# A change to a kernel

A Trainium2 kernel in Tile. Each change is traced through the code before it is run; then its result is given, and at the end why.

## The inputs

From the reference program:

~~~python
D_MODEL = 1024
BATCH = 1
SEQ = 1024
DEPTH = 1
D_MIX = D_MODEL
D_CONV = D_MIX // 2
CONV_GROUPS = 8
D_GLA = D_MIX - D_CONV
GLA_HEADS = 4
HEAD_V = D_GLA // GLA_HEADS
HEAD_K = HEAD_V // 2
D_GLA_K = GLA_HEADS * HEAD_K
GATE_RANK = 16
GATE_NORMALIZER = 16.0
CHUNK = 64
D_FF = 2816
CONV_WIDTH = 3
EPS = 1e-6
SPLIT_SIZES = (D_CONV, D_CONV, D_CONV,
               D_GLA_K, D_GLA_K, D_GLA, D_GLA,
               GATE_RANK, GATE_RANK)
D_IN = sum(SPLIT_SIZES)
kernel_name = "hybrid_shortconv_gla_convffn_encoder"
_drawn_inputs = setup_inputs
def setup_inputs(seed: int = 0) -> dict:
    key = jax.random.key(seed)
    ks = jax.random.split(key, 20)
    f32 = jnp.float32
    nrm = lambda k, shape, scale: jax.random.normal(k, shape, f32) * scale
    gain = lambda k, shape: 1.0 + 0.05 * jax.random.normal(k, shape, f32)
    return {
        "x": jax.random.normal(ks[0], (BATCH, SEQ, D_MODEL), f32),
        "norm_mix_pre": gain(ks[1], (DEPTH, D_MODEL)),
        "norm_mix_post": gain(ks[2], (DEPTH, D_MODEL)),
        "norm_ffn_pre": gain(ks[3], (DEPTH, D_MODEL)),
        "norm_ffn_post": gain(ks[4], (DEPTH, D_MODEL)),
        "w_in": nrm(ks[5], (DEPTH, D_MODEL, D_IN), D_MODEL ** -0.5),
        "conv_a": nrm(ks[6], (DEPTH, CONV_WIDTH, D_CONV), CONV_WIDTH ** -0.5),
        "gate_up_fwd": nrm(ks[7], (DEPTH, GATE_RANK, D_GLA_K), GATE_RANK ** -0.5),
        "gate_bias_fwd": nrm(ks[8], (DEPTH, D_GLA_K), 0.1),
        "gate_up_bwd": nrm(ks[9], (DEPTH, GATE_RANK, D_GLA_K), GATE_RANK ** -0.5),
        "gate_bias_bwd": nrm(ks[10], (DEPTH, D_GLA_K), 0.1),
        "gla_head_norm": gain(ks[11], (DEPTH, HEAD_V)),
        "w_out": nrm(ks[12], (DEPTH, D_MIX, D_MODEL), D_MIX ** -0.5),
        "w_up": nrm(ks[13], (DEPTH, D_MODEL, 2 * D_FF), D_MODEL ** -0.5),
        "conv_ffn": nrm(ks[14], (DEPTH, CONV_WIDTH, 2 * D_FF), CONV_WIDTH ** -0.5),
        "w_down": nrm(ks[15], (DEPTH, D_FF, D_MODEL), D_FF ** -0.5),
    }
def setup_inputs(seed=0):
    import zlib
    import numpy as np
    out = dict(_drawn_inputs(seed))
    spreads = {}
    factors = {'gate_bias_fwd': 4.621, 'gate_bias_bwd': 4.306}
    for name, (base, spread) in spreads.items():
        noise = np.random.default_rng([zlib.crc32(name.encode()), seed]).standard_normal(out[name].shape)
        drawn = base * np.exp(spread * noise) if base else spread * noise
        out[name] = jnp.asarray(drawn.astype(out[name].dtype))
    for name, factor in factors.items():
        out[name] = (out[name] * factor).astype(out[name].dtype)
    return out
~~~

## The kernel

This version passes the check below. Parts that the changes do not touch are left out, as marked.

~~~python
from contextlib import ExitStack
import concourse.bass as bass
import concourse.tile as tile
from concourse import mybir
from concourse.masks import make_identity
from concourse._compat import with_exitstack
F32 = mybir.dt.float32
F32R = mybir.dt.float32r
I32 = mybir.dt.int32
AF = mybir.ActivationFunctionType
ALU = mybir.AluOpType
PSUM = bass.MemoryType.PSUM
DRAM = bass.MemoryType.DRAM
P = 128
D = 1024
L = 1024
KT = D // P
NT = L // P
HALF = 512
HEADS = 4
DK = 64
DV = 128
CH = 64
NC = L // CH
RANK = 16
FF = 2816
NFC = FF // P
EPS = 1e-6
O_GB, O_GC, O_GV, O_Q, O_K, O_V, O_GO, O_LR = 0, 512, 1024, 1536, 1792, 2048, 2560, 3072
VR = 544
VH = VR // 2
NQ = NFC // 2
NG = -(-NFC // 4)
N_IDLE = 26
# ... lines 35 to 55 left out
):
# ... lines 57 to 63 left out
    edge = ctx.enter_context(tc.tile_pool(name="edge", bufs=1, side="right"))
    edge.tile([P, 56], F32, tag="fill", name="fill_r")
    cpool = ctx.enter_context(tc.tile_pool(name="cpool", bufs=1))
    actp = ctx.enter_context(tc.tile_pool(name="actp", bufs=4))
    ypool = ctx.enter_context(tc.tile_pool(name="ypool", bufs=8))
    wpool = ctx.enter_context(tc.tile_pool(name="wpool", bufs=6))
    rawp = ctx.enter_context(tc.tile_pool(name="rawp", bufs=3))
    psp = ctx.enter_context(tc.tile_pool(name="psp", bufs=4, space=PSUM))
    dramp = ctx.enter_context(tc.tile_pool(name="dramp", bufs=8, space=DRAM))
    def ps_tile(name):
        return psp.tile([P, 1024], F32, tag="ps", name=name)
    def act_tile(name):
        return actp.tile([P, KT, HALF], F32R, tag="act", name=name)
    wu_d = dramp.tile([P, 4, 4, HALF], F32, tag="wud", name="wud", bufs=1)
    wu_p = {c: dramp.tile([P, 4, 4, P], F32, tag="wup", name=f"wup{c}", bufs=2) for c in (4, 5)}
    wd_d = [dramp.tile([P, 4, HALF], F32, tag="wdd", name=f"wdd{q}", bufs=NQ) for q in range(NQ)]
    def row_tile(name):
        return ypool.tile([P, D], F32, tag="y", name=name)
    def up_begin(k, tile, after):
        t = [tile(f"wu{k}{x}").rearrange("p (a n) -> p a n", a=2) for x in "gv"]
        for c, w in zip((0, FF), t):
            if after is not None:
                nc.gpsimd.tensor_copy(w[:, 0, 0:1], after)
            load = nc.gpsimd.dma_start(out=w, in_=w_up[:, k::4, c : c + HALF])
        loads.append(load)
        return t
    def block_sums(ag, av):
        nc.gpsimd.tensor_add(av[:, 1], av[:, 0], av[:, 1])
        nc.gpsimd.tensor_sub(av[:, 0], ag[:, 0], av[:, 0])
        nc.gpsimd.tensor_sub(ag[:, 0], av[:, 1], ag[:, 0])
        nc.gpsimd.tensor_sub(ag[:, 1], ag[:, 1], ag[:, 0])
    def up_end(k, ag, av):
        block_sums(ag, av)
        nc.gpsimd.dma_start(out=wu_d[:, 1:3, k, :], in_=av)
        nc.gpsimd.dma_start(out=wu_d[:, 0:4:3, k, :], in_=ag)
    def pair_begin(c, tile, after):
        t = [tile(f"wp{c}{x}") for x in "gv"]
        for o, w in zip((c, NFC + c), t):
            if after is not None:
                nc.gpsimd.tensor_copy(w[:, 0:1], after)
            v = w.rearrange("p (k n) -> p k n", n=P)
            for ks in (slice(0, 4), slice(4, KT)):
                load = nc.gpsimd.dma_start(out=v[:, ks], in_=w_up[:, ks, o * P : (o + 1) * P])
        loads.append(load)
        return [w.rearrange("p (a n) -> p a n", a=2) for w in t]
    def pair_end(c, ag, av):
        block_sums(ag, av)
        nc.gpsimd.dma_start(out=wu_p[c][:, 1:3].rearrange("p a k n -> p a (k n)"), in_=av)
        nc.gpsimd.dma_start(out=wu_p[c][:, 0:4:3].rearrange("p a k n -> p a (k n)"), in_=ag)
    def down_begin(q, tile, after):
        w1, w2 = (tile(f"wd{2 * q + i}r") for i in range(2))
        for i, w in enumerate((w1, w2)):
            if after is not None:
                nc.gpsimd.tensor_copy(w[:, 0:1], after)
            load = nc.gpsimd.dma_start(out=w, in_=w_down[(2 * q + i) * P : (2 * q + i + 1) * P, :])
        loads.append(load)
        return w1, w2
    def down_end(q, w1, w2):
        lo, hi = slice(0, HALF), slice(HALF, D)
        nc.gpsimd.tensor_sub(w1[:, lo], w1[:, hi], w1[:, lo])
        nc.gpsimd.tensor_sub(w1[:, hi], w2[:, hi], w1[:, hi])
        nc.gpsimd.tensor_sub(w2[:, hi], w2[:, hi], w1[:, lo])
        nc.gpsimd.tensor_sub(w2[:, lo], w2[:, lo], w2[:, hi])
        for i, w in enumerate((w1, w2)):
            nc.gpsimd.dma_start(out=wd_d[q][:, 2 * i : 2 * i + 2, :].rearrange("p a t -> p (a t)"), in_=w)
    def border_tile(name):
        return wpool.tile([P, D], F32R, tag="w", name=name).bitcast(F32)
    def late_tile(name):
        return sp.tile([P, D], F32, tag="r", name=name)
# ... lines 133 to 135 left out
    def side(tile=row_tile, after=None, ahead=0):
        if jobs:
            begin, end, i = jobs.pop(0)
            begun.append((end, i, begin(i, tile, after)))
        while len(begun) > ahead:
            end, i, t = begun.pop(0)
            with tc.issue_after(loads[-1].ins) if ahead else ExitStack():
                end(i, *t)
    NPB = 21
    eps = cpool.tile([P, 1], F32, tag="eps", name="eps")
    prm = cpool.tile([P, P + NPB], F32, tag="prm", name="prm")
    ident = cpool.tile([P, P], F32, tag="ident", name="ident")
    make_identity(nc, ident)
    nc.vector.memset(eps, EPS)
    small = ctx.enter_context(tc.tile_pool(name="small", bufs=4))
    small.tile([P, 32], F32, tag="fill", name="fill_l", bufs=1)
    pinned = [False]
    def keep(ins):
        return tc.keep_in_program_order(ins) if pinned[0] else ins
    def rstd_of(ss, width, rest=None):
        n = ss.shape[1]
        v = small.tile([P, n], F32, tag=f"rv{n}", name="rv", bufs=4 if n == 1 else 2)
        a = small.tile([P, n], F32, tag=f"rs{n}", name="rs", bufs=4 if n == 1 else 2)
        t = small.tile([P, n], F32, tag=f"rt{n}", name="rt", bufs=4 if n == 1 else 2)
        bias = eps[:, 0:1] if rest is None else rest
        keep(nc.scalar.activation(a, ss, AF.Ln, bias=bias, scale=1.0 / width))
        keep(nc.vector.tensor_scalar(v, ss, 1.0 / width, bias, op0=ALU.mult, op1=ALU.add))
        keep(nc.scalar.activation(a, a, AF.Exp, scale=-0.5))
        if n == 1:
            keep(nc.vector.scalar_tensor_tensor(t, a, v[:, 0:1], a, op0=ALU.mult, op1=ALU.mult))
        else:
            nc.vector.tensor_mul(t, a, a)
            nc.vector.tensor_mul(t, t, v)
        keep(nc.vector.tensor_scalar(t, t, -0.5, 1.5, op0=ALU.mult, op1=ALU.add))
        keep(nc.vector.tensor_mul(a, a, t))
        return a
    def gain_tile(pool, g, name, bufs):
        t = pool.tile([P, D], F32, tag=name, name=name, bufs=bufs)
        nc.sync.dma_start(out=t, in_=g[0:1, :].broadcast_to([P, D]))
        return t
    def split_weight(raw, shape, name, pool=None, tag="w"):
        pool = pool or wpool
        hi = pool.tile(shape, F32R, tag=tag, name=name + "h")
        lo = pool.tile(shape, F32R, tag=tag, name=name + "l")
        nc.scalar.copy(hi, raw)
        nc.vector.tensor_sub(lo, raw, hi.bitcast(F32))
        return hi, lo
    def load_cols(pieces, name):
        n = sum(w for _, _, w in pieces)
        raw = rawp.tile([P, KT, n], F32, tag="raw", name=name + "r")
        o = 0
        for src, c0, w in pieces:
            nc.sync.dma_start(out=raw[:, :, o : o + w], in_=src[:, :, c0 : c0 + w])
            o += w
        return split_weight(raw, [P, KT, n], name)
    def act_table(name):
        tc.keep_in_program_order(nc.scalar.preload_act_table_set(name))
    def feature_chunk_halves(w, act, name, apart=False):
        wh, wl = w
        ps = ps_tile(name)
# ... lines 196 to 207 left out
    between = []
    def feature_chunk(w, act, name):
        wh, wl = w
        ps = ps_tile(name)
        o = [ps[:, hf * HALF : (hf + 1) * HALF] for hf in range(2)]
        for k in range(KT):
            for a, wt in ((0, wh), (1, wh), (0, wl)):
                for hf in range(2):
                    nc.tensor.matmul(o[hf], wt[:, k, :], act[hf][a][:, k, :], start=(k == 0 and wt is wh and a == 0),
                                     stop=(k == KT - 1 and wt is wl))
            if between:
                between.pop(0)()
        return ps
# ... lines 221 to 238 left out
    def transpose_split(h, act, t, name, parts=1):
        for _ in transpose_steps(h, act, t, name, parts):
            pass
    hT = [(act_tile(f"hTh{i}"), act_tile(f"hTl{i}")) for i in range(2)]
    mix = ExitStack()
    gp = mix.enter_context(tc.tile_pool(name="gp", bufs=1))
    V = [gp.tile([P, HEADS * DV], F32, tag=f"V{t}", name=f"V{t}") for t in range(NT)]
    lrT = gp.tile([96, L], F32R, tag="lrT", name="lrT")
    up96 = gp.tile([96, HEADS, P], F32R, tag="up96", name="up96")
    gates = ExitStack()
    tp = gates.enter_context(tc.tile_pool(name="tp", bufs=1, side="right"))
    yT = [None] * KT
    def split(hi, lo, src):
        nc.scalar.copy(hi, src)
        nc.vector.tensor_sub(lo, src, hi.bitcast(F32))
    def product(o, a, b, start):
        (ah, al), (bh, bl) = a, b
        for k in range(4):
            for q, (w, m) in enumerate(((ah, bh), (ah, bl), (al, bh))):
                nc.tensor.matmul(o, w[:, k, :], m[:, k, :], start=start and k == 0 and q == 0, stop=k == 3 and q == 2,
                                 skip_group_check=True)
    def bank(name):
        return ps_tile(name)[:, 0:HALF]
    g_sums = [None] * 4
    g_last = [None] * 2
    def gate_sums(i, ps):
        sl = slice(i * P, (i + 1) * P)
        if i % 2 == 0:
            g_last[i // 2] = row_tile(f"gl{i}").rearrange("p (i k t) -> p i k t", i=2, t=P)
        last = g_last[i // 2][:, i % 2]
        g_sums[i] = row_tile(f"gs{i}").rearrange("p (k t) -> p k t", t=P)
        t3, t2 = g_sums[i][:, 0:4], g_sums[i][:, 4:8]
        nc.scalar.copy(last, ps[:, 4:8, :])
        nc.vector.tensor_sub(t3, last, ps[:, 0:4, :])
        nc.vector.tensor_add(t2, t3, hT[0][0][:, 0:4, sl].bitcast(F32))
        nc.vector.tensor_add(t2, t2, hT[0][1][:, 0:4, sl].bitcast(F32))
    def gate_sum_1(i):
        last = g_last[i // 2][:, i % 2]
        nc.vector.tensor_sub(last, last, g_sums[i][:, 4:8])
        return last
    def gate_sum_4(i):
        sl = slice(i * P, (i + 1) * P)
        t4 = g_sums[i][:, 4:8]
        nc.gpsimd.tensor_sub(t4, hT[0][0][:, 4:8, sl].bitcast(F32), t4)
        nc.gpsimd.tensor_add(t4, t4, hT[0][1][:, 4:8, sl].bitcast(F32))
        return t4
    def gate_block(pool, n, src):
        v = pool.tile([P, KT, HALF], F32R, tag="t", name=f"gt{n}").rearrange("p (a k) t -> p a k t", a=2)
        for i in range(4):
            sl = slice(i * P, (i + 1) * P)
            split(v[:, 0, :, sl], v[:, 1, :, sl], src(i))
        return v[:, 0], v[:, 1]
    def gate_load(c):
        raw = rawp.tile([P, KT, P], F32, tag="raw", name=f"go{c}r")
        nc.sync.dma_start(out=raw, in_=w_in[:, :, O_GO + c * P : O_GO + (c + 1) * P])
        return raw
    def gate_operand(raw, shape, name):
        h, l = (wpool.tile(shape, F32R, tag="w", name=f"{name}{x}") for x in "hl")
        split(h, l, raw)
        return h, l
    def gate_weights(p, rg):
        h, l = gate_operand(rg, [P, KT, P], f"go{p}")
        return (h[:, 0:4], l[:, 0:4]), (h[:, 4:8], l[:, 4:8])
    def gate_tiles(p, names):
        return [wpool.tile([P, KT, P], F32R, tag="w", name=f"gs{p}{x}") for x in names]
    def gate_sums_w(rg, rv, w):
        split(w[:, 0], w[:, 1], rv[:, 4:8])
        block_sums(*(r.rearrange("p (a k) n -> p a (k n)", a=2) for r in (rg, rv)))
        return {"a22": (w[:, 0], w[:, 1])}
    def gate_operands(s, rg, rv, tiles):
        for raw, (h, l), names in zip((rg, rv), tiles, (("s2", "s4"), ("s3", "s1"))):
            split(h, l, raw)
            for a, name in enumerate(names):
                s[name] = h[:, 4 * a : 4 * a + 4], l[:, 4 * a : 4 * a + 4]
    act_table("natural_log_exp_and_others")
    with ExitStack() as n1:
        np_ = n1.enter_context(tc.tile_pool(name="np", bufs=2))
        xts = [np_.tile([P, D], F32, tag="x", name=f"x{t}", bufs=4) for t in range(NT)]
        lr96 = np_.tile([P, NT, 96], F32R, tag="lr96", name="lr96", bufs=1)
        def load_x(t):
            nc.sync.dma_start(out=xts[t], in_=x[t * P : (t + 1) * P, :])
        def load_vr(i):
            pool = rawp if i < 3 else np_
            raw = pool.tile([P, 2, VR], F32, tag="raw", name=f"vr{i}r", bufs=3 if i < 3 else 1)
            nc.sync.dma_start(out=raw[:, :, 0:512], in_=w_in[:, 2 * i : 2 * i + 2, O_V : O_V + 512])
            nc.sync.dma_start(out=raw[:, :, 512:VR], in_=w_in[:, 2 * i : 2 * i + 2, O_LR : O_LR + 32])
            return raw
# ... lines 326 to 332 left out
        stk = np_.tile([P, 2, P], F32, tag="stk", name="stk", bufs=1)
# ... lines 334 to 341 left out
        def vr_tiles(i):
            pool = wpool if i < 3 else np_
            return [pool.tile([P, 2, VR], F32R, tag="w", name=f"vr{i}{c}") for c in "hl"]
        vrw = [vr_tiles(i) for i in range(4)]
        def split_hi(i):
            keep(nc.scalar.copy(vrw[i][0], vraw[i]))
        def split_lo(i):
            keep(nc.vector.tensor_sub(vrw[i][1], vraw[i], vrw[i][0].bitcast(F32)))
        def norm_stats(t):
            hs[t] = h = np_.tile([P, D], F32, tag="h", name=f"h{t}")
            ss = small.tile([P, 1], F32, tag="ss", name=f"ss{t}")
            keep(nc.scalar.activation(h, xts[t], AF.Square, accum_out=ss))
            return rstd_of(ss, D)
        def norm_scale(t, rs, parts=1):
            for i in range(parts):
                r = slice(i * D // parts, (i + 1) * D // parts)
                keep(nc.vector.scalar_tensor_tensor(hs[t][:, r], xts[t][:, r], rs[:, 0:1], g1[:, r],
                                                    op0=ALU.mult, op1=ALU.mult))
# ... lines 360 to 378 left out
        def take(it, n):
            for _ in range(n):
                next(it, None)
# ... lines 382 to 385 left out
        rs = norm_stats(0)
# ... lines 387 to 438 left out
        nc.tensor.transpose(pp[:, 0:P], stk[:, 0, :], ident)
        nc.tensor.transpose(pp[:, P : P + NPB], stk[0:NPB, 1, :], ident[0:NPB, 0:NPB])
        prm_in = nc.vector.tensor_copy(prm, pp[:, 0 : P + NPB])
        pt = ps_tile("plr")
        for t in range(NT):
            nc.tensor.transpose(pt[0:96, t * P : (t + 1) * P], lr96[:, t, :].bitcast(F32), ident)
        nc.vector.tensor_copy(lrT, pt[0:96, :])
        up_raw = np_.tile([32, HEADS, P], F32, tag="upraw", name="upraw", bufs=1)
        nc.gpsimd.memset(up_raw, 0.0)
        nc.sync.dma_start(out=up_raw[0:RANK, :, 0:DK], in_=gate_up_fwd[0].rearrange("r (h d) -> r h d", d=DK))
        nc.sync.dma_start(out=up_raw[RANK : 2 * RANK, :, DK:P], in_=gate_up_bwd[0].rearrange("r (h d) -> r h d", d=DK))
        with tc.issue_after(prm_in.ins):
            nc.vector.tensor_copy(up96[0:32], up_raw)
            nc.vector.tensor_copy(up96[32:64], up_raw)
            nc.vector.tensor_sub(up96[64:96], up_raw, up96[0:32].bitcast(F32))
    tp2 = gates.enter_context(tc.tile_pool(name="tp2", bufs=3, side="right"))
    for p in range(2):
        product(pa[p], a[p][1], b1[1], False)
    with tc.issue_after(copied.ins):
        qk0 = load_cols([(w_in, O_Q, DK), (w_in, O_K, DK)], "qk0")
    ps_qk0 = feature_chunk(qk0, hT, "pqk0")
    w = rawp.tile([P, 2, 4, P], F32R, tag="raw", name="gv0")
    t13, t24 = gate_tiles(0, ("3h", "3l")), gate_tiles(0, ("2h", "2l"))
    gs = [gate_sums_w(rg, rv, w)]
    gate_operands(gs[0], rg, rv, (t24, t13))
    gT[1] = gate_block(tp2, 1, lambda i: t1[i])
    lo, hi = slice(0, HALF), slice(HALF, L)
    cg = [row_tile(f"yT{4 + 2 * p}") for p in range(2)]
    for p in range(2):
        nc.scalar.copy(cg[p][:, lo], pa[p])
    gT[3] = gate_block(tp2, 3, lambda i: g_sums[i][:, 0:4])
    gT[4] = gate_block(tp2, 4, lambda i: t4[i])
    gT[5] = tuple(x[:, 4:8] for x in hT[1])
    for p in range(2):
        w = gs[p]
        pb, pc = bank(f"pgb{p}"), bank(f"pgc{p}")
        product(pb, w["s2"], gT[2], True)
        nc.vector.tensor_add(cg[p][:, hi], cv[p][:, lo], pb)
        product(pc, w["s1"], gT[1], True)
        added = nc.vector.tensor_add(cv[p][:, hi], cv[p][:, lo], pc)
        if p == 0:
            rg, rv = gate_load(2), gate_load(3)
            w1 = wpool.tile([P, 2, 4, P], F32R, tag="w", name="gv1")
            with tc.issue_after(added.ins):
                gs.append(gate_sums_w(rg, rv, w1))
        product(pb, w["s3"], gT[3], False)
        added = nc.vector.tensor_add(cv[p][:, hi], cv[p][:, hi], pb)
        if p == 0:
            tiles = gate_tiles(1, ("2h", "2l")), gate_tiles(1, ("3h", "3l"))
            with tc.issue_after(added.ins):
                gate_operands(gs[1], rg, rv, tiles)
        product(pc, w["s4"], gT[5], False)
        nc.vector.tensor_add(cg[p][:, hi], cg[p][:, hi], pc)
        product(pb, w["a22"], gT[4], False)
        nc.vector.tensor_add(cv[p][:, lo], cv[p][:, lo], pb)
        yT[4 + 2 * p], yT[5 + 2 * p] = cg[p], cv[p]
    gates.close()
    gp = mix.enter_context(tc.tile_pool(name="gp2", bufs=1))
    def ffn_tap(t, r):
        return prm[:, t * 44 + r : t * 44 + r + 1]
    def conv_tap(t, r):
        return prm[:, 132 + t * 4 + r : 132 + t * 4 + r + 1]
    g_head = prm[:, 144:145]
    def gate_bias(h):
        return prm[:, 145 + h : 146 + h]
    mask = gp.tile([P, 2, CH], I32, tag="mask", name="mask")
    rst = gp.tile([P, NC, CH], F32, tag="rst", name="rst")
    rstv = rst.rearrange("p c i -> p (c i)")
    Am = gp.tile([P, 2, HALF], F32, tag="Am", name="Am")
    nc.gpsimd.memset(rst, 1.0)
    nc.gpsimd.memset(rst[0:DK, :, 0:1], 0.0)
    nc.gpsimd.memset(rst[DK:P, :, CH - 1 : CH], 0.0)
    mtmp = Am.rearrange("p a i -> p (a i)")[:, 0 : 2 * CH].rearrange("p (a i) -> p a i", a=2)
    nc.gpsimd.memset(mtmp, 1.0)
    for hf in range(2):
        r = slice(hf * CH, (hf + 1) * CH)
        nc.gpsimd.affine_select(out=mtmp[r, 0, :], in_=mtmp[r, 0, :], pattern=[[1, CH]], base=0,
                                channel_multiplier=-1, compare_op=ALU.is_ge, fill=0.0)
        nc.gpsimd.affine_select(out=mtmp[r, 1, :], in_=mtmp[r, 1, :], pattern=[[-1, CH]], base=0,
                                channel_multiplier=1, compare_op=ALU.is_ge, fill=0.0)
    nc.vector.tensor_copy(mask, mtmp)
    nc.gpsimd.memset(Am, 0.0)
    units = ExitStack()
    mp = units.enter_context(tc.tile_pool(name="mp", bufs=1, side="right"))
    def unit(tag, name, dt=F32, bufs=1):
        return mp.tile([P, L], dt, tag=tag, name=name, bufs=bufs)
    S = mp.tile([P, NC, DV], F32, tag="S", name="S")
    nc.vector.memset(S[0:DK, 0, :], 0.0)
    nc.vector.memset(S[DK:P, NC - 1, :], 0.0)
    last_act = [None]
    left = []
    copied, gated = {}, [None]
    def gla_head(h):
        if h:
            w = load_cols([(w_in, O_Q + h * DK, DK), (w_in, O_K + h * DK, DK)], f"qk{h}")
            ps = feature_chunk(w, hT, f"pqk{h}")
        else:
            ps = ps_qk0
        qd = unit("qd", f"qd{h}", bufs=2)
        kd = unit("kd", f"kd{h}")
        nc.scalar.activation(qd[0:DK], ps[0:DK], AF.Copy, scale=DK ** -0.5)
        nc.scalar.activation(qd[DK:P], ps[0:DK], AF.Copy, scale=DK ** -0.5)
        nc.vector.tensor_copy(kd[0:DK], ps[DK:P])
        nc.scalar.copy(kd[DK:P], ps[DK:P])
        yield
        pg = ps_tile(f"pg{h}")
        for hf in range(2):
            nc.tensor.matmul(pg[:, hf * HALF : (hf + 1) * HALF], up96[:, h, :], lrT[:, hf * HALF : (hf + 1) * HALF],
                             start=True, stop=True)
        m = unit("m", f"m{h}")
        cum = unit("cum", f"cum{h}")
        with tc.issue_after(gated[0].ins) if h == 1 else ExitStack():
            nc.scalar.activation(cum, pg, AF.Abs, bias=gate_bias(h))
        nc.vector.tensor_scalar(m, pg, gate_bias(h), 0.0, op0=ALU.add, op1=ALU.min)
        nc.scalar.activation(cum, cum, AF.Exp, scale=-1.0)
        nc.scalar.activation(cum, cum, AF.Ln, bias=1.0)
        nc.vector.tensor_sub(m, m, cum)
        nc.vector.tensor_tensor_scan(cum[0:DK], rstv[0:DK], m[0:DK], 0.0, op0=ALU.mult, op1=ALU.add)
        nc.vector.tensor_tensor_scan(cum[DK:P, ::-1], rstv[DK:P, ::-1], m[DK:P, ::-1], 0.0, op0=ALU.mult, op1=ALU.add)
        cl = small.tile([P, NC], F32, tag="cl", name=f"cl{h}", bufs=2)
        dec = small.tile([P, NC], F32, tag="dec", name=f"dec{h}", bufs=2)
        cumv = cum.rearrange("p (c i) -> p c i", i=CH)
        nc.vector.tensor_copy(cl[0:DK], cumv[0:DK, :, CH - 1])
        nc.vector.tensor_copy(cl[DK:P], cumv[DK:P, :, 0])
        s = 1.0 / 16.0
        nc.scalar.activation(dec, cl, AF.Exp, scale=s)
        kin = unit("kin", f"kin{h}")
        nc.scalar.activation(m, cum, AF.Exp, scale=s)
        nc.scalar.activation(kin, cum, AF.Exp, scale=-s)
        nc.vector.tensor_sub(cumv, cl.unsqueeze(2).to_broadcast([P, NC, CH]), cumv)
        nc.scalar.activation(cum, cum, AF.Exp, scale=s)
        nc.vector.tensor_mul(qd, qd, m)
        nc.vector.tensor_mul(kin, kin, kd)
        nc.vector.tensor_mul(cum, cum, kd)
        yield
        A = gp.tile([P, HALF], F32, tag="A", name=f"A{h}")
        tiles = {}
        def decayed():
            pk = ps_tile(f"pko{h}")
            for t in range(NT):
                nc.tensor.transpose(pk[:, t * P : (t + 1) * P], cum[:, t * P : (t + 1) * P], ident)
            tiles["koT"] = unit("koT", f"koT{h}")
            copied[h] = nc.scalar.copy(tiles["koT"], pk)
        def scores(i):
            if i == 0:
                tiles["sc"] = ps_tile(f"sc{h}")
            sc = tiles["sc"]
            for c in range(4 * i, 4 * i + 4):
                r = slice((c % 2) * CH, (c % 2 + 1) * CH)
                tk = slice(c * CH, (c + 1) * CH)
                for d in range(2):
                    dr = slice(d * DK, (d + 1) * DK)
                    o0 = d * HALF + (c // 2) * CH
                    nc.tensor.matmul(sc[r, o0 : o0 + CH], kin[dr, tk], qd[dr, tk], start=True, stop=True)
            if i == 3:
                for d in range(2):
                    nc.vector.copy_predicated(
                        Am[:, d, :].rearrange("p (c i) -> p c i", i=CH),
                        mask[:, d : d + 1, :].to_broadcast([P, NC // 2, CH]),
                        sc[:, d * HALF : (d + 1) * HALF].rearrange("p (c i) -> p c i", i=CH))
                nc.vector.tensor_add(A, Am[:, 0, :], Am[:, 1, :])
        def states(i):
            b = i // 2
            if i % 2 == 0:
                tiles["kv"] = ps_tile(f"kv{h}_{b}")
            kv = tiles["kv"]
            for c8 in range(4 * (i % 2), 4 * (i % 2) + 4):
                t = b * 4 + c8 // 2
                par = c8 % 2
                r = slice(par * CH, (par + 1) * CH)
                o0 = par * HALF + (c8 // 2) * DV
                nc.tensor.matmul(kv[:, o0 : o0 + DV], tiles["koT"][r, t * P : (t + 1) * P], V[t][r, h * DV : (h + 1) * DV],
                                 start=True, stop=True)
            if i % 2 == 0:
                return
            kvv = kv.rearrange("p (a i d) -> p a i d", a=2, d=DV)
            for par in range(2):
                lo_c = b * 8 + par
                n = 4 if lo_c + 6 + 1 <= NC - 1 else 3
                nc.scalar.copy(S[0:DK, lo_c + 1 : lo_c + 1 + 2 * n - 1 : 2, :], kvv[0:DK, par, 0:n, :])
                i0 = 1 if lo_c == 0 else 0
                c0 = lo_c + 2 * i0
                n = 4 - i0
                last_act[0] = nc.scalar.copy(S[DK:P, c0 - 1 : c0 - 1 + 2 * n - 1 : 2, :], kvv[DK:P, par, i0:4, :])
            if b == 1:
                scan()
        def step_f(c):
            nc.vector.scalar_tensor_tensor(S[0:DK, c + 1, :], S[0:DK, c, :], dec[0:DK, c : c + 1], S[0:DK, c + 1, :],
                                           op0=ALU.mult, op1=ALU.add)
        def step_b(c):
            nc.vector.scalar_tensor_tensor(S[DK:P, c - 1, :], S[DK:P, c, :], dec[DK:P, c : c + 1], S[DK:P, c - 1, :],
                                           op0=ALU.mult, op1=ALU.add)
        def scan():
            for c in range(1, 8):
                step_f(c)
            for i in range(8, 15):
                step_b(NC + 6 - i)
                step_f(i)
            for c in range(7, 0, -1):
                step_b(c)
        def all_states():
            for step in left:
                step()
            left.clear()
            for i in range(4):
                states(i)
        between.extend((decayed, lambda: None, all_states, lambda: None, lambda: [scores(i) for i in range(4)]))
        yield
        po = ps_tile(f"po{h}")
        for inner in (True, False):
            for c in range(NC) if inner else (c for g in range(0, NC, 4) for c in (g, g + 2, g + 1, g + 3)):
                t, par = divmod(c, 2)
                o0 = par * HALF + t // 2 * DV
                o = po[t % 2 * CH : (t % 2 + 1) * CH, o0 : o0 + DV]
                if inner:
                    r = slice(par * CH, (par + 1) * CH)
                    nc.tensor.matmul(o, A[r, t * CH : (t + 1) * CH], V[t][r, h * DV : (h + 1) * DV],
                                     start=t < 2, stop=False, skip_group_check=True)
                else:
                    nc.tensor.matmul(o, qd[:, c * CH : (c + 1) * CH], S[:, c, :], start=False, stop=True,
                                     skip_group_check=True)
        on = unit("sq", f"on{h}")
        ov = on.rearrange("p (t d) -> p t d", d=DV)
        ss = small.tile([P, NT], F32, tag="ssh", name=f"ssh{h}", bufs=2)
        with tc.high_priority() if h == 0 else ExitStack():
            nc.scalar.activation(on, po, AF.Square)
            nc.vector.reduce_sum(out=ss, in_=ov, axis=mybir.AxisListType.X)
            rs = rstd_of(ss, DV)
            nc.vector.tensor_mul(ov, po.rearrange("p (t d) -> p t d", d=DV), rs.unsqueeze(2).to_broadcast([P, NT, DV]))
        yield
        def outputs():
            pt = ps_tile(f"pot{h}")
            ptv = pt.rearrange("p (a b c i) -> p a b c i", b=2, c=2, i=CH)
            for s in range(NT):
                nc.tensor.transpose(ptv[:, s % 4, :, s // 4, :], on[:, s * P : (s + 1) * P], ident)
            nc.vector.scalar_tensor_tensor(yT[4 + h], pt, g_head, yT[4 + h], op0=ALU.mult, op1=ALU.mult)
        if h + 1 < HEADS:
            left.append(outputs)
        else:
            outputs()
    def conv_tile(j, last):
        w = load_cols([(w_in, O_GC + j * P, P)], f"gc{j}")
        ps = feature_chunk(w, hT, f"pgc{j}")
        c = unit("cc", f"c{j}")
        nc.scalar.copy(c, ps)
        yield
        w = load_cols([(w_in, O_GV + j * P, P)], f"gv{j}")
        ps = feature_chunk(w, hT, f"pgv{j}")
        nc.vector.tensor_mul(c, c, ps)
        u = unit("cu", f"u{j}")
        nc.scalar.activation(u, c, AF.Copy, scale=conv_tap(1, j))
        nc.vector.scalar_tensor_tensor(u[:, 1:L], c[:, 0 : L - 1], conv_tap(0, j), u[:, 1:L], op0=ALU.mult, op1=ALU.add)
        nc.vector.scalar_tensor_tensor(u[:, 0 : L - 1], c[:, 1:L], conv_tap(2, j), u[:, 0 : L - 1],
                                       op0=ALU.mult, op1=ALU.add)
        yield
        w = load_cols([(w_in, O_GB + j * P, P)], f"gb{j}")
        yT[j] = ypool.tile([P, L], F32, tag="y", name=f"yT{j}")
        if last:
            pinned[0] = True
            for i, ps in enumerate(feature_chunk_halves(w, hT, f"pgb{j}", True)):
                if i % 2:
                    r = slice(i // 2 * HALF, (i // 2 + 1) * HALF)
                    nc.vector.tensor_mul(yT[j][:, r], u[:, r], ps[:, r])
            pinned[0] = False
        else:
            nc.vector.tensor_mul(yT[j], u, feature_chunk(w, hT, f"pgb{j}"))
    def conv_steps():
        for j in range(4):
            yield from conv_tile(j, j == 3)
            yield
    fill = conv_steps()
    gla = [gla_head(h) for h in range(HEADS)]
    for p in range(3):
        side(after=cg[1][:, HALF : HALF + 1], ahead=1)
    next(gla[0])
    next(gla[0])
    side()
    next(fill)
    next(gla[1])
    for h in range(HEADS):
        next(gla[h])
        next(fill)
        if h == 0:
            with tc.issue_after(copied[0].ins):
                for row in yT[4:]:
                    gated[0] = nc.scalar.activation(row, row, AF.Silu)
            act_table("natural_log_exp_and_others")
        if h + 1 < HEADS:
            next(gla[h + 1])
        next(fill)
        next(gla[h])
        if h + 2 < HEADS:
            next(gla[h + 2])
        else:
            next(fill, None)
        next(gla[h], None)
        if h < 2:
            side()
    for _ in fill:
# ... lines 738 to 740 left out
    w2p = ffn.enter_context(tc.tile_pool(name="w2p", bufs=4))
    def act2_tile(name, shape=(P, KT, HALF)):
        return act2.tile(list(shape), F32R, tag="act2", name=name)
    cvp = ffn.enter_context(tc.tile_pool(name="cvp", bufs=3))
    korder = [4, 5, 6, 7, 0, 1, 2, 3]
    def piece(tag, name):
        if tag in ("w", "r"):
            return (w2p if tag == "w" else cvp).tile([P, D], F32R, tag=tag, name=name)
        return unit(tag, name, F32R, 2 if tag == "qd" else 1)
    homes = [("qd", "kd"), ("m", "cum"), ("kin", "koT"), ("qd", "r"), ("r", "r"), ("S",), ("w", "sq"), ("cc", "cu")]
    wo = {}
    for k, home in zip(korder, homes):
        raw = rawp.tile([P, D], F32, tag="raw", name=f"wo{k}r")
        nc.sync.dma_start(out=raw, in_=w_out[k * P : (k + 1) * P, :])
        if len(home) == 1:
            both = mp.tile([P, 2, D], F32R, tag=home[0], name=f"wo{k}")
            wo[k] = both[:, 0, :], both[:, 1, :]
        else:
            wo[k] = tuple(piece(tag, f"wo{k}{c}") for tag, c in zip(home, "hl"))
        with tc.issue_after(last_act[0].ins):
            split(*wo[k], raw)
    yS = [(act_tile(f"yh{i}"), act_tile(f"yl{i}")) for i in range(2)]
    def split_y(hf):
        for k in korder:
            split(yS[hf][0][:, k, :], yS[hf][1][:, k, :], yT[k][:, hf * HALF : (hf + 1) * HALF])
    x2d = [dramp.tile([P, D], F32, tag="x2d", name=f"x2d{t}") for t in range(NT)]
    ep = ExitStack()
    op = ep.enter_context(tc.tile_pool(name="op", bufs=1))
    gpost = gain_tile(op, norm_mix_post, "gpost", 1)
    g2 = gain_tile(op, norm_ffn_pre, "g2", 1)
    hn = [None] * NT
    normed = [None] * NT
    def behind(t):
        stack = ExitStack()
        for ins in normed[t]:
            stack.enter_context(tc.issue_after(ins.ins))
        return stack
    def w_out_tile(t):
        x2 = row_tile(f"x2_{t}")
        nc.sync.dma_start(out=x2, in_=x[t * P : (t + 1) * P, :])
        ps = ps_tile(f"pw{t}")
        yh, yl = yS[t // 4]
        sl = slice((t % 4) * P, (t % 4 + 1) * P)
        for i, k in enumerate(korder):
            wh, wl = wo[k]
            for q, (a, w) in enumerate(((yh, wh), (yh, wl), (yl, wh))):
                for n in range(2):
                    ins = nc.tensor.matmul(ps[:, n * HALF : (n + 1) * HALF], a[:, k, sl], w[:, n * HALF : (n + 1) * HALF],
                                           start=(i == 0 and q == 0), stop=(i == KT - 1 and q == 2))
                    if t == 0:
# ... lines 791 to 793 left out
        ss = small.tile([P, 1], F32, tag="ss", name=f"ssy{t}")
        nc.scalar.activation(tmp, ps, AF.Square, accum_out=ss)
        rs = rstd_of(ss, D)
        nc.vector.scalar_tensor_tensor(tmp, ps, rs[:, 0:1], gpost, op0=ALU.mult, op1=ALU.mult)
        nc.vector.tensor_add(x2, tmp, x2)
        nc.sync.dma_start(out=x2d[t], in_=x2)
        ss = small.tile([P, 1], F32, tag="ss", name=f"ssx{t}")
        normed_a = nc.scalar.activation(tmp, x2, AF.Square, accum_out=ss)
        rs = rstd_of(ss, D)
        normed[t] = normed_a, nc.vector.scalar_tensor_tensor(tmp, x2, rs[:, 0:1], g2, op0=ALU.mult, op1=ALU.mult)
    b1 = []
    sums = [None] * 4
    b22 = [None] * 2
    def h2_transpose(t):
        ps = ps_tile(f"tx2_{t}").rearrange("p (k t) -> p k t", t=P)
        for k in range(KT):
            nc.tensor.transpose(ps[:, k, :], hn[t][:, k * P : (k + 1) * P], ident)
        i = t % 4
        sl = slice(i * P, (i + 1) * P)
        if t == 0:
            b1.extend((act_tile("b1h"), act_tile("b1l")))
# ... lines 815 to 820 left out
        sums[i] = row_tile(f"sums{i}").rearrange("p (k t) -> p k t", t=P)
# ... lines 822 to 840 left out
    def w_tile(name, shape):
        n_w[0] += 1
        pool = wpool if n_w[0] % 10 < 6 else w2p
        return pool.tile(shape, F32R, tag="w", name=name)
    def spare_tile(name):
        return w_tile(name, [P, D]).bitcast(F32)
    n_raw = [0]
    N_R = 2
    def raw_tile(shape, name, ring=2):
        n_raw[0] += 1
        if ring == 2 and n_raw[0] % 6 >= 3:
            return cvp.tile(shape, F32, tag="r", name=name)
        return rawp.tile(shape, F32, tag="raw", name=name)
    def load(shape, src, name, ring=2):
        raw = raw_tile(shape, name, ring)
        nc.sync.dma_start(out=raw, in_=src)
        return raw
    def load_gate(c, ring=2):
        return load([P, KT, P], w_up[:, :, c * P : (c + 1) * P], f"ug{c}r", ring)
    def split_gate(c, rg):
        h, l = (w_tile(f"ug{c}{x}", [P, KT, P]) for x in "hl")
        split(h, l, rg)
        return (h[:, 0:4], l[:, 0:4]), (h[:, 4:8], l[:, 4:8])
    def split_sums(c, z, name):
        h, l = (w_tile(f"us{c}{name}{x}", [P, 2, 4, P]) for x in "hl")
        split(h, l, z)
        return (h[:, 0], l[:, 0]), (h[:, 1], l[:, 1])
    def split_last(c, rv):
        w = w_tile(f"uv{c}", [P, 2, 4, P])
        split(w[:, 0], w[:, 1], rv)
        return w[:, 0], w[:, 1]
    pair = {}
    N_EARLY, N_DRAM = 4, 6
    def begin_sums(c, ring=2):
        t = pair.setdefault(c, {})
        g = wu_d[:, :, :, c * P : (c + 1) * P] if c < N_EARLY else wu_p[c]
        t["r23"], t["r14"] = (raw_tile([P, 2, 4, P], f"us{c}{i}r", ring) for i in range(2))
        for i, z in enumerate((t["r23"], t["r14"])):
            for a in range(2):
                nc.sync.dma_start(out=z[:, a], in_=g[:, 2 * i + a])
        r = (NFC + c) * P
        t["rv"] = load([P, 4, P], w_up[:, 4:8, r : r + P], f"uv{c}r", ring)
    def sum_tile(c, i, shape, name):
        if c % 2 == 0:
            pool, tag = ((sp, "r"), (sp, "r"), (cvp, "r"), (cvp, "r"))[i]
        else:
            pool, tag = ((rawp, "raw"), (rawp, "raw"), (rawp, "raw"), (cvp, "r"))[i]
        return pool.tile(shape, F32, tag=tag, name=name)
    def make_sums(c):
        t = pair.setdefault(c, {})
        t["rg"], rv = (sum_tile(c, i, [P, KT, P], f"u{x}{c}r") for i, x in enumerate("gv"))
        for w, o in ((t["rg"], c), (rv, NFC + c)):
            nc.sync.dma_start(out=w, in_=w_up[:, :, o * P : (o + 1) * P])
        t["r23"], t["r14"] = (sum_tile(c, 2 + i, [P, 2, 4, P], f"us{c}{i}r") for i in range(2))
        t["rv"] = rv[:, 4:8]
        s2, s3, s1, s4 = t["r23"][:, 0], t["r23"][:, 1], t["r14"][:, 0], t["r14"][:, 1]
        nc.gpsimd.tensor_add(s1, rv[:, 0:4], rv[:, 4:8])
        nc.gpsimd.tensor_sub(s2, s1, t["rg"][:, 0:4])
        nc.gpsimd.tensor_sub(s3, t["rg"][:, 0:4], rv[:, 0:4])
        nc.gpsimd.tensor_sub(s4, t["rg"][:, 4:8], s2)
    def begin(c, t=None):
        pair[c] = {}
        raw = load_gate(c, 0)
        with ExitStack() if t is None else behind(t):
            pair[c]["a11"], pair[c]["a12"] = split_gate(c, raw)
    def first(c, pa=None, cv=None):
        s = pair[c]
        s["pa"] = bank(f"pa{c}") if pa is None else pa
        s["cv"] = row_tile(f"cv{c}") if cv is None else cv
        product(s["pa"], s["a11"], (b1[0][:, 0:4], b1[1][:, 0:4]), True)
    def first_out(c):
        nc.scalar.copy(pair[c]["cv"][:, 0:HALF], pair[c]["pa"])
    def second(c):
        s = pair[c]
        product(s["pa"], s["a12"], (b1[0][:, 4:8], b1[1][:, 4:8]), False)
    def early_cv(c):
        return cvp.tile([P, D], F32, tag="r", name=f"cv{c}")
# ... lines 918 to 929 left out
    act2 = ffn.enter_context(tc.tile_pool(name="act2", bufs=3, side="right"))
    sp = ffn.enter_context(tc.tile_pool(name="sp", bufs=N_R))
    h2_transpose(5)
    early = [ps_tile(f"pa{i}") for i in range(2)]
    def early_bank(c):
        return early[c // 2][:, c % 2 * HALF : (c % 2 + 1) * HALF]
# ... lines 936 to 950 left out
    T = {}
    def block_tile(n, name):
        T[n] = act_tile(name) if n in (1, 2) else act2_tile(name)
        v = T[n].rearrange("p (a k) t -> p a k t", a=2)
        T[n] = (v[:, 0], v[:, 1])
        return T[n]
    def split_block(n, src):
        h, l = block_tile(n, f"t{n}")
        for i in range(4):
            sl = slice(i * P, (i + 1) * P)
            split(h[:, :, sl], l[:, :, sl], src(i))
    def last_block(i):
        return b22[i // 2][:, i % 2]
    def sum_1(i):
        t1, t2 = sums[i][:, 0:4], sums[i][:, 4:8]
        nc.vector.tensor_sub(t1, last_block(i), t2)
        return t1
    def sum_4(i):
        sl = slice(i * P, (i + 1) * P)
        t4 = sums[i][:, 4:8]
        nc.vector.tensor_sub(t4, b1[0][:, 4:8, sl].bitcast(F32), t4)
        nc.vector.tensor_add(t4, t4, b1[1][:, 4:8, sl].bitcast(F32))
        return t4
# ... lines 974 to 979 left out
    act_d = [dramp.tile([P, 7, HALF], F32, tag="actd", name=f"actd{q}", bufs=NQ) for q in range(NQ)]
    odd = {}
    def dwconv(r, src, name):
        u = row_tile(name)
        nc.scalar.activation(u, src, AF.Copy, scale=ffn_tap(1, r))
        nc.vector.scalar_tensor_tensor(u[:, 1:L], src[:, 0 : L - 1], ffn_tap(0, r), u[:, 1:L], op0=ALU.mult, op1=ALU.add)
        nc.vector.scalar_tensor_tensor(u[:, 0 : L - 1], src[:, 1:L], ffn_tap(2, r), u[:, 0 : L - 1],
                                       op0=ALU.mult, op1=ALU.add)
        return u
    def up(c, before=iter(())):
# ... lines 990 to 994 left out
        if N_EARLY <= c + 2 < N_DRAM:
            g = (sp, cvp)[c % 2].tile([P, KT, P], F32, tag="r", name=f"ug{c + 2}r")
# ... lines 997 to 1055 left out
        last_act[0] = nc.scalar.activation(ug, ug, AF.Silu)
# ... lines 1057 to 1082 left out
    gpost2 = rawp.tile([P, D], F32, tag="raw", name="gpost2")
# ... lines 1084 to 1112 left out
    open_tile = [None]
    def passes(o, h, l, t, start, stop, r=slice(0, HALF)):
        sl = slice(t * P, (t + 1) * P)
        for i, (a, b) in enumerate(((h, h), (h, l), (l, h))):
            nc.tensor.matmul(o, a[:, 0, sl], b[:, 1, r], start=start and i == 0, stop=stop and i == 2,
                             skip_group_check=True)
    def big_product(m, banks, start):
        for q in range(NQ):
            h, l = operands(m, q)
            for t in range(4):
                passes(banks[t], h, l, t, start and q == 0, q == NQ - 1)
    def four_banks(name):
        tiles = [ps_tile(f"{name}{i}") for i in range(2)]
        return [tiles[t % 2][:, t // 2 * HALF : (t // 2 + 1) * HALF] for t in range(4)]
    lo, hi = slice(0, HALF), slice(HALF, D)
    y = [row_tile(f"y{t}") for t in range(NT)]
    def evict(rows, half, bank, add=None):
        for t in range(4):
            o = y[rows + t][:, half]
            if add is None:
                nc.scalar.copy(o, bank[t])
            else:
                done = nc.vector.tensor_add(o, y[add[0] + t][:, add[1]], bank[t])
        return done if add else None
# ... lines 1137 to 1158 left out
    def out_tile(t):
        x2 = raw_tile([P, D], f"x2r{t}")
        (nc.gpsimd if t < 4 else nc.sync).dma_start(out=x2, in_=x2d[t])
        o = w_tile(f"o{t}", [P, D]).bitcast(F32)
        yg = w_tile(f"yg{t}", [P, D]).bitcast(F32)
        ss = small.tile([P, 3], F32, tag="ssf", name=f"ssf{t}")
        return x2, o, yg, ss
    def finish(t, x2, yg, o, rs):
        if t == NT - 2:
            nc.scalar.activation(o, yg, AF.Copy, scale=rs[:, 0:1])
            nc.gpsimd.tensor_add(o, o, x2)
            nc.gpsimd.dma_start(out=out[t * P : (t + 1) * P, :], in_=o)
            return
        for r in (lo, hi) if t == NT - 1 else (slice(0, D),):
            nc.vector.scalar_tensor_tensor(o[:, r], yg[:, r], rs[:, 0:1], x2[:, r], op0=ALU.mult, op1=ALU.add)
            (nc.gpsimd if t < 4 else nc.sync).dma_start(out=out[t * P : (t + 1) * P, r], in_=o[:, r])
    for t in range(4):
        x2, o, yg, ss = out_tile(t)
# ... lines 1177 to 1182 left out
        x2, o, yg, ss = out_tile(r4)
# ... lines 1184 to 1207 left out
_INS = ['x', 'norm_mix_pre', 'norm_mix_post', 'norm_ffn_pre', 'norm_ffn_post', 'w_in', 'conv_a',
        'gate_up_fwd', 'gate_bias_fwd', 'gate_up_bwd', 'gate_bias_bwd', 'gla_head_norm',
        'w_out', 'w_up', 'conv_ffn', 'w_down']
_OUTS = [((1, 1024, 1024), 'float32')]
def kernel(**inputs):
# ... lines 1213 to 1219 left out
    for name in _INS:
        a = _np.ascontiguousarray(inputs[name])
        arrays[f"in_{name}_dram"] = a
        args.append(nc.dram_tensor(f"in_{name}_dram", a.shape, _mybir.dt.from_np(a.dtype), kind="ExternalInput").ap())
    for i, (shape, dtype) in enumerate(_OUTS):
        dt = _mybir.dt.from_np(_np.dtype(dtype))
        args.append(nc.dram_tensor(f"out_{i}_dram", shape, dt, kind="ExternalOutput").ap())
# ... lines 1227 to 1232 left out
~~~

## The check

Each version is built for the chip and then run in the instruction-level simulator with its race detector on. The run must end, and the outputs must be finite and agree with the reference within bounds. A version can fail by a data race, a semaphore race, a deadlock, NaN or inf, wrong values, a read of memory that it has not written, or a refusal by the build. The simulator fills memory that was never written with NaN and refuses most reads of bytes that still belong to an earlier tile. Tile gives a tile its slot at its first write; tiles of one tag take their slots in the order in which the code first writes them, while other ready work may be reordered; a deadlock over slots is found when the kernel is built.

## Change 1, to the kernel above

~~~diff
--- before.py
+++ after.py
@@ -523,9 +523,8 @@
     def unit(tag, name, dt=F32, bufs=1):
         return mp.tile([P, L], dt, tag=tag, name=name, bufs=bufs)
     S = mp.tile([P, NC, DV], F32, tag="S", name="S")
-    nc.vector.memset(S[0:DK, 0, :], 0.0)
-    nc.vector.memset(S[DK:P, NC - 1, :], 0.0)
-    last_act = [None]
+    nc.vector.memset(S[:, 0, :], 0.0)
+    last_act, stepped = [None], [None]
     left = []
     copied, gated = {}, [None]
     def gla_head(h):
@@ -561,7 +560,8 @@
         nc.vector.tensor_copy(cl[0:DK], cumv[0:DK, :, CH - 1])
         nc.vector.tensor_copy(cl[DK:P], cumv[DK:P, :, 0])
         s = 1.0 / 16.0
-        nc.scalar.activation(dec, cl, AF.Exp, scale=s)
+        nc.scalar.activation(dec[0:DK], cl[0:DK], AF.Exp, scale=s)
+        nc.scalar.activation(dec[DK:P], cl[DK:P, ::-1], AF.Exp, scale=s)
         kin = unit("kin", f"kin{h}")
         nc.scalar.activation(m, cum, AF.Exp, scale=s)
         nc.scalar.activation(kin, cum, AF.Exp, scale=-s)
@@ -617,46 +617,49 @@
                 n = 4 if lo_c + 6 + 1 <= NC - 1 else 3
                 nc.scalar.copy(S[0:DK, lo_c + 1 : lo_c + 1 + 2 * n - 1 : 2, :], kvv[0:DK, par, 0:n, :])
                 i0 = 1 if lo_c == 0 else 0
-                c0 = lo_c + 2 * i0
+                c1 = NC - lo_c - 6
                 n = 4 - i0
-                last_act[0] = nc.scalar.copy(S[DK:P, c0 - 1 : c0 - 1 + 2 * n - 1 : 2, :], kvv[DK:P, par, i0:4, :])
+                last_act[0] = nc.scalar.copy(S[DK:P, c1 : c1 + 2 * n - 1 : 2, :],
+                                             kvv[DK:P, par, i0:4, :][:, ::-1, :])
             if b == 1:
-                scan()
-        def step_f(c):
-            nc.vector.scalar_tensor_tensor(S[0:DK, c + 1, :], S[0:DK, c, :], dec[0:DK, c : c + 1], S[0:DK, c + 1, :],
-                                           op0=ALU.mult, op1=ALU.add)
-        def step_b(c):
-            nc.vector.scalar_tensor_tensor(S[DK:P, c - 1, :], S[DK:P, c, :], dec[DK:P, c : c + 1], S[DK:P, c - 1, :],
-                                           op0=ALU.mult, op1=ALU.add)
-        def scan():
-            for c in range(1, 8):
-                step_f(c)
-            for i in range(8, 15):
-                step_b(NC + 6 - i)
-                step_f(i)
-            for c in range(7, 0, -1):
-                step_b(c)
+                for c in range(1, NC - 1):
+                    stepped[0] = nc.vector.scalar_tensor_tensor(S[:, c + 1, :], S[:, c, :], dec[:, c : c + 1],
+                                                                S[:, c + 1, :], op0=ALU.mult, op1=ALU.add)
         def all_states():
-            for step in left:
-                step()
-            left.clear()
             for i in range(4):
                 states(i)
         between.extend((decayed, lambda: None, all_states, lambda: None, lambda: [scores(i) for i in range(4)]))
         yield
-        po = ps_tile(f"po{h}")
-        for inner in (True, False):
-            for c in range(NC) if inner else (c for g in range(0, NC, 4) for c in (g, g + 2, g + 1, g + 3)):
+        tiles["po"] = ps_tile(f"po{h}") if h else None
+        def out_of(c):
+            t, par = divmod(c, 2)
+            o0 = par * HALF + t // 2 * DV
+            return tiles["po"][t % 2 * CH : (t % 2 + 1) * CH, o0 : o0 + DV]
+        def from_states(turn):
+            for c in range(NC):
+                d = c % 2 ^ turn
+                r = slice(d * DK, (d + 1) * DK)
+                nc.tensor.matmul(out_of(c), qd[r, c * CH : (c + 1) * CH], S[r, NC - 1 - c if d else c, :],
+                                 start=False, stop=turn == 1, skip_group_check=True)
+        def first_turn():
+            if h == 0:
+                tiles["po"] = ps_tile(f"po{h}")
+            for c in range(NC):
                 t, par = divmod(c, 2)
-                o0 = par * HALF + t // 2 * DV
-                o = po[t % 2 * CH : (t % 2 + 1) * CH, o0 : o0 + DV]
-                if inner:
-                    r = slice(par * CH, (par + 1) * CH)
-                    nc.tensor.matmul(o, A[r, t * CH : (t + 1) * CH], V[t][r, h * DV : (h + 1) * DV],
-                                     start=t < 2, stop=False, skip_group_check=True)
-                else:
-                    nc.tensor.matmul(o, qd[:, c * CH : (c + 1) * CH], S[:, c, :], start=False, stop=True,
-                                     skip_group_check=True)
+                r = slice(par * CH, (par + 1) * CH)
+                nc.tensor.matmul(out_of(c), A[r, t * CH : (t + 1) * CH], V[t][r, h * DV : (h + 1) * DV],
+                                 start=t < 2, stop=False, skip_group_check=True)
+            from_states(0)
+        if h == 0:
+            between.extend([lambda: None] * 6 + [first_turn])
+            yield
+        else:
+            first_turn()
+            for step in left:
+                step()
+            left.clear()
+        po = tiles["po"]
+        from_states(1)
         on = unit("sq", f"on{h}")
         ov = on.rearrange("p (t d) -> p t d", d=DV)
         ss = small.tile([P, NT], F32, tag="ssh", name=f"ssh{h}", bufs=2)
@@ -725,6 +728,8 @@
             act_table("natural_log_exp_and_others")
         if h + 1 < HEADS:
             next(gla[h + 1])
+        if h == 0:
+            next(gla[h])
         next(fill)
         next(gla[h])
         if h + 2 < HEADS:
~~~

### Trace

1. The hunks in order.
- H1: one memset `S[:, 0, :]`; `stepped` added.
- H2: `dec[DK:P]` is written from `cl[DK:P, ::-1]`.
- H3: backward copies into `S[DK:P]` go to mirrored slots; one 128-partition scan; the `left` steps leave `all_states`.
- H4: `po` (tag `ps`, 4 slots of 2 banks) is filled by `first_turn` and `from_states`, with K=64 matmuls on rows 0:64 or 64:128; for h=0 a new `yield` and seven entries in `between`; `left` is drained after `first_turn()`.
- H5: an extra `next(gla[h])` for h=0.

2. H1 and H3, slots of `S[DK:P]`. Chunk c used to land in slot c-1 and should now land in 15-(c-1) = 16-c.
- b=0, par=0: lo_c=0, i0=1, c1=10, n=3, slice 10:15:2 = 10, 12, 14; reversed i = 3, 2, 1 are chunks 6, 4, 2.
- b=0, par=1: c1=9, n=4, slots 9, 11, 13, 15 from chunks 7, 5, 3, 1.
- b=1, par=0: c1=2, slots 2, 4, 6, 8 from chunks 14, 12, 10, 8.
- b=1, par=1: c1=1, slots 1, 3, 5, 7 from chunks 15, 13, 11, 9.

Each matches 16-c. Slots 1..15 are rewritten per head and slot 0 is the memset, which the scan never writes. All 16 slots have a writer on both halves.

3. H2 and the scan. `dec[DK:P, j]` = exp(s·cl[15-j]). With S'[j] = old S[15-j], step j gives S'[j+1] += S'[j]·dec_old[15-j], which is `step_b(15-j)`. For j = 1..14 that is old c = 14..1, the old order. Forward steps c = 1..14 are unchanged. Both tensor inputs and the pointer scalar start at partition 0. The reversed ScalarE reads are new, on SBUF `cl` and on PSUM `kvv`; both reverse a free dimension only. The Trainium skill does not say whether ScalarE takes a negative step, so a build refusal is not excluded, and no printed line forces one.

4. Values of `from_states`. `d = c % 2 ^ turn` parses as (c % 2) ^ turn. Turn 0: c=0 reads forward `S[0:64, 0]`, c=1 backward `S[64:128, 14]`, c=15 backward slot 0. Turn 1 swaps the directions. Slot 15-c of the mirrored half is old slot c, so the two turns sum to the old K=128 product. `qd[r]` and `S[r]` start on the same partition, 0 or 64. The `start=t < 2` flags come at c=0..3, one per bank and partition half; later first writes find clear bits on their own columns and overwrite.

5. Generator count. `gla_head(0)` now has five segments. Calls: two before the loop, `next(gla[h])`, the H5 call, the `next(gla[h])` after the second `next(fill)`, and the closing `next(gla[h], None)`. That is six calls for five yields plus the tail, so six segments, correcting the count above: qk, gates, queueing of `between`, queueing of `first_turn`, turn 1 with the norm, outputs. The first `next(fill)` of trip 0 runs the gv0 chunk, 8 k steps, popping 5 entries. The second runs gb0 through `feature_chunk` (j=0 is not last); 7 entries are popped at k=0..6, so `first_turn` runs after k=6 and `tiles["po"]` is set before `po = tiles["po"]`.

6. `ps` slots in allocation order: pgv0, pko0, kv0_0, kv0_1, sc0, pg1, pgb0, po0, pqk2, pgc1, pko1, pot0 no longer here, kv1_0, kv1_1, sc1, pg2, pgv1, po1, pot0. sc0 needs one of pko0/kv freed, by ScalarE copies that depend only on earlier PE work. po0 is first written while pgb0 is open; older tiles are freed by readers that need no later PE work. No cycle shows here.

7. Tag `sq`, `bufs=1`. `on{h}` must wait for `on{h-1}` to be read by `outputs`, which is now traced after `first_turn()` and before `on = unit("sq", ...)`. For h=1: pot0 transposes, then `from_states(1)`, then the Square into on1. The reader precedes the new writer. For h=3, `left` holds outputs of head 2, drained the same way; head 3 calls `outputs()` directly. `yT[4 + h]` was gated by Silu in trip 0, earlier.

8. Single tile `S` across heads. `from_states(1)` of head h is traced before the next trip's `all_states`, and Tile tracks that write-after-read. Tag `qd` has 2 slots: qd2 is written after `from_states(1)` of head 0 in the code, so its slot frees in order.

9. Row tiles into one bank. The Trainium skill page "PSUM — Partial Sum Buffer" states that different row tiles may not access one bank at the same time, that software must synchronise them, and that two such writes into one bank × quadrant raise the collision error. The Trainium skill page "TensorE: Matmul & The Clock Gate" states that matmuls on different row groups run concurrently, in order of start and end only. `out_of(c)` lies in bank `par` = c % 2.
- Inner pass: rows `par`, bank `par`. Rows 0:64 go to bank 0, rows 64:128 to bank 1.
- Turn 0: d = c % 2, the same pairing; consistent with the inner pass.
- Turn 1: d = 1 - c % 2. Rows 64:128 now write bank 0, rows 0:64 write bank 1.

The question is what orders turn 0 against turn 1 on each bank.

10. Head 0. After `first_turn` at k=6, k=7 of gb0 issues six full-array matmuls (K=128) into pgb0, then turn 1. These occupy all rows between the turns, but they are plain PE instructions in queue order, with no semaphore on the turn-0 writes, and nothing pins them there.

11. Heads 1 to 3. Between the turns the code places eight `pot{h-1}` transposes, also full-array, into another tile. Their inputs `on{h-1}` were produced a whole trip earlier, while turn 0 depends on the scan. `pot` has its own name but shares tag `ps`, so its first write follows po's first write (inner c=0), not turn 0. The inner matmuls need `A`; turn 0 needs the scan. No `issue_after` or `keep_in_program_order` ties the transposes between the turns, and `stepped[0]` is assigned but no printed line reads it. Even in traced order, the same `po` region is written from rows 0:64 and then from rows 64:128: for c=14, bank 0, partitions 64:128, columns 384:512. c=14 of turn 0 is the second last matmul of the turn. Both writers are on TensorE, where Tile gives queue order only, which does not cover different row tiles in one bank. No other engine reads `po` between the turns, and no semaphore wait on the turn-0 writes stands between them. The separation rests on intervening K=128 work alone, and whether the detector counts that as ordering is not shown in the printed lines.

12. Weighing. Slots, decays, flags, generator steps and pool slots all close. Two open points remain: the negative-step ScalarE operands, a possible refusal with no rule against it shown, and the switch of row tile per bank between turn 0 and turn 1, against a stated hardware rule with no wait line. In traced order a full-array instruction stands between the turns for every head: gb0's k=7 for head 0, the `pot` transposes for the others, and matmuls complete in order. The riskiest access is turn 1, c=0, rows 64:128 into bank 0; what closes it is `for step in left: step()` after `first_turn()`, provided the scheduler keeps that place. The transposes are ready earlier than turn 0 and unpinned, so they are likely to be hoisted, leaving the turns adjacent. A PSUM bank conflict on `po` is the more probable first event.

Verdict before the run: it fails with a data race (chance of passing: 42 in 100).

### Result

The version failed with a data race.

~~~text
PsumBankConflict: PSUM bank conflict (core 0): PE WRITE(po0_1689) and the earlier PE WRITE(po0_1689) both use PSUM bank 6, partitions 0-31, and nothing orders them: the earlier instruction is PE instruction #975 and engine PE is only synchronized with PE instructions through #884. PSUM collision: two Tensor Engine matmuls from different row tiles (stationary operands at SBUF partitions 0 and 64, tiling mode 64x64) write the same PSUM bank quadrant (partitions 0-63 and 0-63) without ordering. The PE array runs different row tiles of one tiling mode concurrently; on trn2 this is NRT error 1004 (PSUM_COLLISION) at 4 or more fp32 columns per matmul and silently wrong sums at 1-2 columns.
Prior Instruction I-1718 :  PE Matmult out=[dt.float32@po0_1689_set+384:[[1024, 64], [1, 128]]] in=[dt.float32@S_1261_set+1536:[[2048, 64], [1, 128]], dt.float32@qd0_1293_set+768:[[1024, 64], [1, 64]]] start_tensor_calc=False stop_tensor_calc=False tile_size=(64, 64) tile_position=(0, 0) 
Current Instruction I-1729 :  PE Matmult wait:S[DVE_49]>=171 out=[dt.float32@po0_1689_set:[[1024, 64], [1, 128]]] in=[dt.float32@S_1261_set+132992:[[2048, 64], [1, 128]], dt.float32@qd0_1293_set+65536:[[1024, 64], [1, 64]]] start_tensor_calc=False stop_tensor_calc=True tile_size=(64, 64) tile_position=(64, 0) 
~~~

## Trying a fix

Steps 9 and 10 found it. I-1718 is turn 0, c=12 (`qd0` 768, rows 0:64). I-1729 is turn 1, c=0 (`S` slot 15, rows 64:128). Both write `po0`'s first bank; PE synchronization reaches only #884, not #975. A cross-engine wait must separate the turns for every head.

~~~diff
--- before.py
+++ after.py
@@ -641,5 +641,5 @@
                 r = slice(d * DK, (d + 1) * DK)
                 nc.tensor.matmul(out_of(c), qd[r, c * CH : (c + 1) * CH], S[r, NC - 1 - c if d else c, :],
-                                 start=False, stop=turn == 1, skip_group_check=True)
+                                 start=False, stop=True, skip_group_check=True)
         def first_turn():
             if h == 0:
@@ -651,4 +651,6 @@
                                  start=t < 2, stop=False, skip_group_check=True)
             from_states(0)
+            tiles["ss"] = small.tile([P, NT], F32, tag="ssh", name=f"ssh{h}", bufs=2)
+            nc.vector.tensor_copy(tiles["ss"], tiles["po"].rearrange("p (q d) -> p q d", d=DV)[:, :, 0])
         if h == 0:
             between.extend([lambda: None] * 6 + [first_turn])
@@ -663,5 +665,5 @@
         on = unit("sq", f"on{h}")
         ov = on.rearrange("p (t d) -> p t d", d=DV)
-        ss = small.tile([P, NT], F32, tag="ssh", name=f"ssh{h}", bufs=2)
+        ss = tiles["ss"]
         with tc.high_priority() if h == 0 else ExitStack():
             nc.scalar.activation(on, po, AF.Square)
~~~

The copy reads one column of all eight 128-column blocks on all 128 partitions, so it waits for every turn-0 output, and each turn-1 write waits for it. `ss` is later overwritten by the reduction, so no memory is added. `stop=True` leaves accumulation unchanged. The copy needs only work traced earlier, so no cycle appears. Values past this stop, and faults in later heads, remain untested. Chance of passing: 85 in 100.

The patched version passed the check.

The pass confirms that reading `po` between the turns orders them for all four heads. It cures the fault in the simulator; the patched version was not run on a chip. The cause's "must separate the turns" by a cross-engine wait is too strong: a separate PSUM tile for each row tile also keeps them out of one bank. The patch gives up overlap between the turns. `stop=True` was not tested alone. No other printed place needs mending.

## Why change 1 failed

By the message and the Trainium skill page "PSUM — Partial Sum Buffer", different row tiles must not use one bank at once, and software must synchronise them. The original kernel kept each 64-row tile on bank `par` and used K=128 for the states. In the change, turn 1 puts each row tile on the other bank, with only queue order after turn 0.

On a chip, overlap of these 128-column writes would raise error 1004 by that page; not run.

The trace in hindsight. Step 9 decided it. Step 12 named the right access, turn 1, c=0, but its "what closes it is `for step in left: step()`" is false: that branch is not taken for head 0, and in heads 1 to 3 it places between the turns only unpinned transposes into `pot` and a VectorE read of `pot`, and neither makes turn 1 wait for turn 0. The hoisting of the `pot` transposes was a guess and plays no part in the reported pair; step 10 covered the real place. Step 3's doubt is settled for build and simulator: the patched version keeps both reversed ScalarE reads and passed. Step 11's doubt about the detector is settled only in that no ordering was found for this pair; the schedule of the K=128 matmuls is not printed.

To carry over. When a K=128 matmul is split into two K=64 matmuls on partitions 0:64 and 64:128, list for each PSUM bank and quadrant which row tile writes it over all passes. If both do, look for a real wait or separate PSUM tiles; TensorE work traced in between, pinned or not, is not a wait.
